# A change to a kernel

A Trainium2 kernel in raw Bass. Each change is traced through the code before it is run; then its result is given, and at the end why.

## The inputs

From the reference program:

~~~python
D_MODEL = 1024
BATCH = 1
SEQ = 512
DEPTH = 2
HEAD_DIM = 64
D_RNN = D_MODEL // 2
H_RNN = D_RNN // HEAD_DIM
RNN_BLOCK = D_RNN // H_RNN
CONV_W = 4
RG_C = 8.0
H_FOX = (D_MODEL // 2) // HEAD_DIM
FOX_W = H_FOX * HEAD_DIM
H_SB = D_MODEL // HEAD_DIM
SB_W = H_SB * HEAD_DIM
D_FF = 11 * D_MODEL // 4
Q_BLOCK = 128
RMS_EPS = 1e-6
N_EVEN = (DEPTH + 1) // 2
N_ODD = DEPTH // 2
HY_IN = 2 * D_RNN + 3 * FOX_W + H_FOX
HY_MIX = D_RNN + FOX_W
DEPTH_2 = 1
GRID_W = 64
CTX_LEN = 256
CHUNK = 128
RET_HEADS = 4
RET_DK = 128
RET_DV = 128
ML_HEADS = 4
ML_DH = 128
RET_W = RET_HEADS * RET_DK
RET_VW = RET_HEADS * RET_DV
ML_W = ML_HEADS * ML_DH
N_ML_GATES = 4 * ML_HEADS
FFN_HIDDEN = -((-8 * D_MODEL) // (3 * 256)) * 256
ROPE_BASE = 10000.0
EPS = 1e-6
IN_WIDTHS = (RET_W, RET_W, RET_VW, RET_VW, ML_W, ML_W, ML_W, ML_W, N_ML_GATES, D_MODEL, D_MODEL)
IN_COLS = sum(IN_WIDTHS)
_drawn_inputs = setup_inputs
def setup_inputs(seed=0):
    out = dict(first_inputs(seed))
    for name, value in second_inputs(seed + 1).items():
        if name != "x":
            out[name + "_2"] = value
    return out
def setup_inputs(seed=0):
    import zlib
    import numpy as np
    out = dict(_drawn_inputs(seed))
    spreads = {}
    factors = {'rg_gate_b': 8.0,
     'fox_qk_norm': 4.487,
     'b_ada_2': 2.796,
     'norm1_gain_2': 7.507,
     'norm2_gain_2': 8.0,
     'final_gain_2': 2.834}
    for name, (base, spread) in spreads.items():
        noise = np.random.default_rng([zlib.crc32(name.encode()), seed]).standard_normal(out[name].shape)
        drawn = base * np.exp(spread * noise) if base else spread * noise
        out[name] = __import__('jax').numpy.asarray(drawn.astype(out[name].dtype))
    for name, factor in factors.items():
        out[name] = (out[name] * factor).astype(out[name].dtype)
    return out
~~~

## The kernel

This version passes the check below. Parts that the changes do not touch are left out, as marked.

~~~python
from contextlib import ExitStack
import numpy as np
import concourse.bass as bass
from concourse import mybir
P = 128
D, S, SC = 1024, 512, 256
KT = D // P
FF = 2816
FT = FF // P
UNIT = 2048
UC = 256
FOXH, SBH, HD = 8, 16, 64
NH = 4
TB = S // P
# ... lines 15 to 27 left out
FFN_IN, FFN_OUT = 22, 12
FFN_UNITS = FFN_IN + FFN_OUT
FFN_CHUNKS = (8, 8, 6)
U_FFN = [0, 49, 83, 133, 209]
U_HY, U_HYO, U_SB, U_SBO, U_B2, U_B2O = 34, 45, 117, 129, 167, 205
N_UNITS = 243
class Tally:
    def __init__(self, sem):
        self.sem, self.n = sem, 0
    def up(self, k=1):
        self.n += k
        return self.sem, k
    def now(self):
# ... lines 41 to 50 stand in the diff
    ("rg", "feat", 2), ("mo", "feat", 2)) for i in range(k)]
V_CTX, V_RET, V_PREP, V_ML = 9, 15, 19, 22
UP_VISITS = [v for h in range(2) for v in [("feat", (n, i)) for n in ("br", "bm") for i in range(2)] + [("up", (n, h)) for n in ("ret", "ml")]]
# ... lines 54 to 57 left out
N_NORM = {"ffn0": 0, "mix0": 1, "ffn1": 2, "ffn2": 3, "mix1": 4, "ffn3": 5, "norm1": 6, "norm2": 7, "final": 8}
N_LATE = 6
FFN_NORM = ("ffn0", "ffn1", "ffn2", "ffn3", "norm2")
def build(nc, A):
    ctx = ExitStack()
    with ctx:
        def sb(name, shape, dt=F32):
# ... lines 65 to 70 left out
        PS = ctx.enter_context(nc.psum_tensor("PS", [P, 8, 512], F32))
        XT = sb("XT", [P, KT, S])
        HH, HL = sb("HH", [P, KT, S], F32R), sb("HL", [P, KT, S], F32R)
        RAW = [sb(f"RAW{s}", [P, UNIT]) for s in range(2)]
# ... lines 75 to 79 left out
        SQT, SSACC, RINV = sb("SQT", [P, 2, S]), sb("SSACC", [P, S]), sb("RINV", [P, S])
        HT = sb("HT", [P, 2, S])
        SPT = sb("SPT", [P, 8, 12])
# ... lines 83 to 85 left out
        RCOL = sb("RCOL", [P, TB])
# ... lines 87 to 92 left out
        GH, GL, ADAW, ACC = ff["GH"], ff["GL"], ff["ADAW"], ff["ACC"]
# ... lines 94 to 97 left out
        sbm = layout("sbm", [("Q", [P, 8, S], F32), ("K", [P, 8, S], F32), ("V", [P, TB, D], F32), ("E", [P, 2, 1280], F32),
                             ("SH", [P, 2, 1280], F32R), ("SL", [P, 2, 1280], F32R), ("W", [P, 2, 1280], F32), ("TRI", [P, P], F32R),
                             ("NONE", [P, P], F32R), ("MASK", [P, P], F32R), ("EYE", [P, P], F32R)])
# ... lines 101 to 103 left out
        sby = layout("sby", [("YH", [P, 8, S], F32R), ("YL", [P, 8, S], F32R)])
# ... lines 105 to 108 left out
        b2 = layout("b2", lead + [("ROPE", [P, 2, S], F32), ("SW", [P, 2, S], F32), ("HOLE", [P, 2 * KT, SC], F32), ("CT", [P, KT, SC], F32)])
# ... lines 110 to 125 left out
        raw_loaded = [sem(f"raw_loaded{s}") for s in range(2)]
        T = {n: Tally(sem(n)) for n in (
            "vec_in", "small_in", "x_upd", "const_in", "ada_in", "ada_step", "ada_mm", "ada_mod", "mod_ready", "small", "act_step", "dve_step", "pool_step",
# ... lines 129 to 135 stand in the diff
            "rt_e", "rt_x", "rt_m", "rt_qx", "rt_q", "rt_ce", "rt_ks", "rt_st", "rt_stc", "rt_s", "rt_sm", "rt_o", "rt_out",
# ... lines 137 to 140 left out
        T["cond_ready"] = Tally(sem("cond_ready"))
# ... lines 142 to 148 stand in the diff
        Y0 = {"hy": 0, "sb": 8, "b2": 16}
        OFF = {0: 0, 1: 512, 3: 896, 2: 1024}
        def zs(h):
            return PS[:, 3 * (h % 2):3 * (h % 2) + 3, :].rearrange("p b c -> p (b c)")
# ... lines 153 to 161 left out
        DSUM = mw["KS"][:, :, :, :].rearrange("p a b c -> p (a b c)")
# ... lines 163 to 168 stand in the diff
            if k < V_RET:
# ... lines 170 to 177 left out
        @block.sync
# ... lines 179 to 184 stand in the diff
                sp.dma_start(dst[:, :, 64:P], src[:, :, P:P + 64]).then_inc(raw_loaded[slot], 16)
# ... lines 186 to 197 stand in the diff
            u1 = U_B2 + len(B2_UNITS)
            with sp.Fori(0, (N_UNITS - u1) // 2) as i:
                for s in range(2):
                    sp.wait_ge(T["w_lo"].sem, 2 * i + (u1 + s - 1))
                    load((u1 + s) % 2, 2 * i + (u1 + s))
            for t in range(0, KT, 2):
                sp.wait_ge(T["ht_ready"].sem, 8 * (N_NORM["final"] - N_LATE) + t + 2)
                sp.dma_start(A["out"][:, t:t + 2, :], XT[:, t:t + 2, :]).then_inc(*T["out_stored"].up(16))
            sp.wait_ge(*T["out_stored"].now())
        @block.gpsimd
        def _(pool):
            def const(dst, src):
                pool.dma_start(dst, src).then_inc(*T["const_in"].up(16))
            def conditioning(f):
                def half(u, h):
                    pool.dma_start(ADAW[:, :], A["w_ada"][u, :, 1024 * h:1024 * h + 1024]).then_inc(*T["ada_in"].up(16))
# ... lines 214 to 225 left out
            pool.wait_ge(T["visit_done"].sem, U_HY)
# ... lines 227 to 231 left out
            pool.wait_ge(T["visit_done"].sem, U_FFN[1])
# ... lines 233 to 235 left out
            pool.wait_ge(T["visit_done"].sem, U_SB)
            for n, (name, src) in enumerate((("TRI", "c_tri"), ("NONE", "c_negones"), ("MASK", "c_strict"))):
                const(sbm["W"][:, 0, P * n:P * n + P], A[src])
            pool.wait_ge(T["visit_done"].sem, U_FFN[3] + 1)
            const(b2["CT"][:, :, :], A["ctx"])
            pool.wait_ge(T["visit_done"].sem, U_B2)
            const(b2["ROPE"][:, :, :], A["c_rope"])
            pool.wait_ge(T["rope_done"].sem, 8)
            pool.wait_ge(T["visit_done"].sem, U_B2 + V_RET)
# ... lines 245 to 250 left out
        def _(act):
            st, sm = T["act_step"], T["small"]
            def split_hi(slot, free):
                if free is not None:
                    act.wait_ge(T["visit_done"].sem, free)
                act.activation(WH[slot][:, :], RAW[slot][:, :], ACT.Copy).then_inc(*T["w_hi"].up())
            def split(u):
# ... lines 258 to 270 stand in the diff
                act.activation(dst, src, ACT.Ln, scale=1.0 / width, bias=EPSC[:, 0:1]).then_inc(*st.up())
                act.wait_ge(*st.now())
                return act.activation(dst, dst, ACT.Exp, scale=-0.5)
            def inverse(m):
                logs_table()
                act.wait_ge(T["ss_sum"].sem, m + 1)
                root_inverse(RINV[:, :], PS[:, 4, :], D).then_inc(*T["rms_ready"].up())
            def high_x(name, t):
                act.activation(HH[:, t, :], XT[:, t, :], ACT.Copy, scale=gain_of(name, t)).then_inc(*T["hh_ready"].up())
            def norm(m, shift=None):
                inverse(m)
                if m != N_NORM["final"]:
                    high_parts(m, shift, 0, KT)
# ... lines 284 to 291 left out
            def ffn(n, shift=None, lead=None, tail=None, aside=None):
                u0, v0, m_ = U_FFN[n], U_FFN[n], N_NORM[FFN_NORM[n]]
# ... lines 294 to 301 left out
                def pair(i, first):
# ... lines 303 to 310 left out
                    if not late:
                        act.wait_ge(T["visit_done"].sem, 2 * i + v0 + 1)
# ... lines 313 to 317 left out
                with act.Fori(1, FFN_IN // 2) as i:
                    pair(i, False)
# ... lines 320 to 330 stand in the diff
                    act.wait_ge(T["ss_acc"].sem, 4 * i + (8 * (r + 1) + 2 * j))
                    act.wait_ge(T["x_upd"].sem, 4 * i + (X0 + 8 * r + 2 * j + 2))
                    for m in range(2 * (then is not None)):
                        high_x(then, 4 * i + (2 * j + m))
                    for m in range(2):
                        act.activation(SQT[:, m, :], XT[:, 4 * i + 2 * j + m, :], ACT.Square).then_inc(*T["sq_ready"].up())
                if loop:
                    with act.Fori(0, 2) as i:
                        group(i, 0)
                        group(i, 1)
                else:
                    for i in range(2):
                        group(i, 0)
                        group(i, 1)
            def feat(dst, i, b, func=ACT.Copy, scale=1.0):
# ... lines 346 to 348 left out
            def tok(dst, i, b, blocks=TB, scale=1.0):
# ... lines 350 to 382 left out
                act.wait_ge(T["evac"].sem, 4 if t0 < 4 else 6)
# ... lines 384 to 386 left out
                        act.wait_ge(T["qk_ss"].sem, t - 1)
# ... lines 388 to 391 left out
                    act.wait_ge(T["qk_ss"].sem, t + 1)
                    if t >= 2:
                        act.wait_ge(T["qk_norm"].sem, t - 1)
# ... lines 395 to 398 left out
                act.wait_ge(T["evac"].sem, 7 + i)
# ... lines 400 to 432 left out
            act.wait_ge(T["f_abs"].sem, 1)
# ... lines 434 to 442 left out
            act.wait_ge(T["c_ready"].sem, 1)
# ... lines 444 to 476 left out
            def sb_logs(h):
                E = sbm["E"][:, h % 2, :]
                act.wait_ge(T["sb_z"].sem, h + 1)
                if h >= 2:
                    act.wait_ge(T["sb_sl"].sem, h - 1)
                act.activation(E, zs(h)[:, 0:1280], ACT.Abs).then_inc(*st.up())
                act.wait_ge(*st.now())
                act.activation(E, E, ACT.Exp, scale=-1.0).then_inc(*st.up())
                act.wait_ge(*st.now())
                act.activation(E, E, ACT.Ln, bias=1.0).then_inc(*T["sb_ln"].up())
            def sb_weights(h):
                act.wait_ge(T["sb_tri"].sem, h + 1)
# ... lines 489 to 517 stand in the diff
                for t in range(KT):
# ... lines 519 to 530 left out
                            act.wait_ge(T["visit_done"].sem, U_FFN[3] + FFN_IN + 10)
# ... lines 532 to 537 left out
            def take(k):
                (name, i), b = B2_VISITS[k][1], bank(k)
                act.wait_ge(T["visit_done"].sem, U_B2 + k + 1)
                if name in ("rq", "rk"):
                    scale = P ** -0.5 if name == "rk" else 1.0
# ... lines 543 to 681 left out
        def _(dve):
            st, sm = T["dve_step"], T["small"]
            def split_lo(slot, u):
                dve.wait_ge(T["w_hi"].sem, u + 1)
# ... lines 686 to 692 stand in the diff
                ins.then_inc(*st.up())
                dve.wait_ge(*st.now())
            def low_x(m, name, t):
                dve.wait_ge(T["hh_ready"].sem, t + (8 * m + 1))
                dve.scalar_tensor_tensor(HL[:, t, :], XT[:, t, :], gain_of(name, t), f32(HH[:, t, :]), ALU.mult, ALU.subtract)\
                    .then_inc(*T["h_ready"].up())
            def norm(m, gain, shift=None):
                dve.wait_ge(T["rms_ready"].sem, m + 1)
                final = m == N_NORM["final"]
                def scaled(kt):
                    dst = XT[:, kt, :] if final else HT[:, kt % 2, :]
# ... lines 704 to 713 left out
                def tiles(k0, k1):
# ... lines 715 to 721 left out
                return tiles
            def sum_square(count, slot):
                dve.wait_ge(T["sq_ready"].sem, count + 1)
                dve.wait_ge(T["ss_acc"].sem, count)
# ... lines 726 to 732 stand in the diff
                    last = dve.tensor_scalar(dst[:, t0 + t, UC * i:UC * i + UC], PS[:, b + t // 2, UC * (t % 2):UC * (t % 2) + UC],
                                             RCOL[:, t0 + t:t0 + t + 1], None, ALU.mult)
                return last
# ... lines 736 to 753 left out
            def ffn(n, gain=None, shift=None, scale=0.5, lead=None, tail=None, aside=None):
                u0, m_ = U_FFN[n], N_NORM[FFN_NORM[n]]
# ... lines 756 to 760 left out
                        dve.wait_ge(T["rms_ready"].sem, m_ + 1)
                    if not first or n:
                        dve.wait_ge(T["g_mul"].sem, 2 * i + 22 * n)
                    dve.wait_ge(T["visit_done"].sem, 2 * i + (u0 + 1))
# ... lines 765 to 772 left out
                            dve.wait_ge(T["visit_done"].sem, 2 * i + u0 + 2)
# ... lines 774 to 804 left out
                with dve.Fori(ADA_PER, FFN_IN // 2) as i:
                    pair(i, False, False)
# ... lines 807 to 826 stand in the diff
                    dve.wait_ge(st.sem, cleared)
                    for m in range(2):
                        sum_square(4 * i + (8 * (r + 1) + 2 * j + m), m)
                if loop:
                    with dve.Fori(0, 2) as i:
                        group(i, 0)
                        group(i, 1)
                else:
                    for i in range(2):
                        group(i, 0)
                        group(i, 1)
# ... lines 838 to 841 left out
            a, e, u, l, d, t, la, sp = (SPT[:, k, :] for k in range(8))
# ... lines 843 to 869 left out
                step(dve.tensor_scalar(QKG[:, 0:1], col("qk", 0), HD ** -0.5, None, ALU.mult))
                step(dve.tensor_copy(QKG[:, 1:2], col("qk", 1)))
                dve.tensor_copy(col("ml_b", 1, rows=100)[64:100, :], col("ml_b", 1, rows=36)).then_inc(*T["mlb_in"].up())
            ffn(0, lead=start_sums)
            XC, R, I, UP = hy["XC"], hy["R"], hy["I"], hy["UP"]
# ... lines 875 to 898 left out
                dve.wait_ge(T["qk_rms"].sem, t + 1)
                dve.scalar_tensor_tensor(dst, dst, QKG[:, t // 4:t // 4 + 1], HT[:, t % 2, :], ALU.mult, ALU.mult).then_inc(*T["qk_norm"].up())
            def take(k):
                (name, i), b = HY_VISITS[k][1], hy_bank(k)
                dve.wait_ge(T["visit_done"].sem, U_HY + k + 1)
# ... lines 904 to 913 left out
            dve.wait_ge(T["rms_ready"].sem, N_NORM["mix0"] + 1)
# ... lines 915 to 919 left out
            dve.wait_ge(T["evac"].sem, 2)
# ... lines 921 to 959 left out
            dve.wait_ge(T["evac"].sem, 9)
            step(dve.tensor_scalar(F0, F0, col("fox_b", rows=8), None, ALU.add))
            dve.scalar_tensor_tensor(F1, F0, -1.0, F0, ALU.mult, ALU.max).then_inc(*T["f_abs"].up())
# ... lines 963 to 968 left out
            dve.wait_ge(T["f_ln"].sem, 1)
            step(dve.scalar_tensor_tensor(F0, F0, 0.0, F1, ALU.min, ALU.subtract))
            dve.tensor_tensor_scan(C[0:8, :], F2, F0, 0.0, ALU.mult, ALU.add).then_inc(*T["c_ready"].up())
            take(10)
            dve.wait_ge(T["c_hi"].sem, 1)
            dve.tensor_tensor(hy["CH"][:, 1, :], C, f32(hy["CH"][:, 0, :]), ALU.subtract).then_inc(*T["c_lo"].up())
            for m in range(4):
                dve.wait_ge(T["y_hi"].sem, m + 1)
                dve.tensor_tensor(HY_YL[m], XC[:, m, :], f32(HY_YH[m]), ALU.subtract).then_inc(*T["y_ready"].up())
# ... lines 978 to 990 left out
            def out_low(y, hi, lo, src):
                dve.wait_ge(T["y_hi"].sem, y)
                dve.tensor_tensor(lo, src, f32(hi), ALU.subtract).then_inc(*T["y_ready"].up())
# ... lines 994 to 1005 left out
            for k, (g, lo, j) in enumerate((("norm1", 8, 0), ("norm1", 8, 1), ("norm2", 32, 0))):
                ins = dve.scalar_tensor_tensor(CSC[:, k, :], MOD[:, lo:lo + 8, j], 1.0, col(g, 0, 8), ALU.add, ALU.mult)
                if k < 2:
# ... lines 1009 to 1058 stand in the diff
                    dve.wait_ge(T["csq"].sem, t_ + 1)
# ... lines 1060 to 1091 left out
                            dve.wait_ge(T["evac"].sem, ev(k))
# ... lines 1093 to 1099 left out
            dve.wait_ge(T["evac"].sem, ev(V_RET - 1))
# ... lines 1101 to 1217 left out
            dve.wait_ge(T["evac"].sem, ev(V_UP - 1))
# ... lines 1219 to 1235 left out
                        dve.wait_ge(T["y_hi"].sem, 16 + t + 1)
                        y = b2["RQ" if t < 4 else "MQ"][:, t % 4, :]
                        dve.tensor_tensor(po["YL"][:, t, :], y, f32(po["YH"][:, t, :]), ALU.subtract).then_inc(*T["y_ready"].up())
# ... lines 1239 to 1244 left out
                dve.wait_ge(T["evac"].sem, ev(k + 3))
# ... lines 1246 to 1249 left out
                    dve.wait_ge(T["visit_done"].sem, U_B2 + k + 5)
                    dve.tensor_tensor(HT[:, m % 2, :], PS[:, 4 + m, :], po["BG"][:, m, :], ALU.mult).then_inc(*T["up_c"].up())
                def products_ml(m):
                    dve.wait_ge(T["visit_done"].sem, U_B2 + k + 6)
# ... lines 1254 to 1279 left out
        def _(pe):
# ... lines 1281 to 1286 left out
            def feature_major(slot, xh, xl, banks, tokens=S, k0=0, n=KT, start=True, stop=True, width=UC, ready=None, by=None, m0=0,
                              w0=0):
                wh, wl = (w[slot][:, :].rearrange("p (k c) -> p k c", c=width) for w in (WH, WL))
                for k in range(n):
                    if ready is not None:
                        pe.wait_ge(by or T["h_ready"].sem, ready + k + 1)
                    for m, b in enumerate(banks):
                        c = slice(P * (m0 + m), P * (m0 + m) + P)
                        last = three(PS[:, b, 0:tokens], wh[:, w0 + k, c], wl[:, w0 + k, c], tile(xh, k0 + k, tokens), tile(xl, k0 + k, tokens),
                                     start and k == 0, stop and k == n - 1)
                return last
            def token_major(slot, xh, xl, b, blocks, t0=0):
                wh, wl = (w[slot][:, :].rearrange("p (k c) -> p k c", c=UC) for w in (WH, WL))
                for t in range(blocks):
                    out = PS[:, b + t // 2, UC * (t % 2):UC * (t % 2) + UC]
                    c = slice(P * (t0 + t), P * (t0 + t) + P)
                    for k in range(KT):
                        last = three(out, xh[:, k, c], xl[:, k, c], wh[:, k, :], wl[:, k, :], k == 0, k == KT - 1)
                return last
            def norm(m):
                pe.wait_ge(T["ss_acc"].sem, 8 * (m + 1))
                pe.matmul(PS[:, 4, :], ONES[:, :], SSACC[:, :], start=True, stop=True).then_inc(*T["ss_sum"].up())
            def rms_columns(b):
                for t in range(TB):
                    last = pe.matmul(PS[:, b, t:t + 1], RINV[:, P * t:P * t + P], IDENT[:, 0:1], start=True, stop=True)
                last.then_inc(*T["rcol_mm"].up())
            def ffn(n, aside=None):
                m = N_NORM[FFN_NORM[n]]
                u0, late = U_FFN[n], m < N_LATE
# ... lines 1316 to 1327 left out
                def pair(i, first, carry):
                    for s, banks in ((0, (0, 1)), (1, (2, 3))):
                        pe.wait_ge(T["w_lo"].sem, 2 * i + (u0 + s + 1))
                        if not first:
                            pe.wait_ge(T["g_mul" if s else "a_ready" if late else "silu_ready"].sem, 2 * i + 22 * n)
                        feature_major((u0 + s) % 2, HH, HL, banks, ready=8 * m if first and s == 0 else None)\
                            .then_inc(*T["visit_done"].up())
# ... lines 1335 to 1339 left out
                with pe.Fori(1, ADA_PER) as i:
# ... lines 1341 to 1348 stand in the diff
                        pe.wait_ge(T["w_lo"].sem, 2 * len(chunks) * i + (u + 1))
                        if g0 is not None:
# ... lines 1351 to 1357 stand in the diff
                            aside(len(chunks) * (2 * i + j) + c)
                if loop:
                    with pe.Fori(0, 2) as i:
# ... lines 1361 to 1369 stand in the diff
                    last = feature_major(u % 2, HH, HL, (b,) if kind == "gates" else (b, b + 1), ready=ready)
                elif kind == "cgates":
                    last = feature_major(u % 2, hc["HCH"], hc["HCL"], (b,), tokens=SC)
                elif kind == "tok":
                    last = token_major(u % 2, HH, HL, b, TB)
                else:
                    last = token_major(u % 2, hc["HCH"], hc["HCL"], b, 2)
                last.then_inc(*T["visit_done"].up())
# ... lines 1378 to 1381 left out
                    pe.wait_ge(T["evac"].sem, EV["hy"] + k - 1)
# ... lines 1383 to 1391 left out
                    pe.wait_ge(T["qk_sq"].sem, t + 1)
                    if t >= 2:
                        pe.wait_ge(T["qk_rms"].sem, t - 1)
# ... lines 1395 to 1397 left out
                    pe.wait_ge(T["rms_ready"].sem, N_NORM["mix0"] + 1)
# ... lines 1399 to 1416 left out
            pe.wait_ge(T["evac"].sem, EV["sb"])
# ... lines 1418 to 1429 left out
            def values(out_bank, h, v, probs, widths):
                r = slice(64 * (h % 2), 64 * (h % 2) + 64)
                for j in range(TB):
                    last = pe.matmul(PS[r, out_bank, P * j:S], v[:, j, HD * h:HD * h + HD], probs(j), start=j == 0, stop=True,
                                     skip_group_check=True)
                return last
            pe.wait_ge(T["qk_norm"].sem, 8)
            pe.wait_ge(T["c_lo"].sem, 1)
            pe.wait_ge(T["fx_const"].sem, 1)
            fox_scores(0)
            for h in range(FOXH):
# ... lines 1441 to 1451 left out
                if h >= 4 and h % 2 == 0:
                    pe.wait_ge(T["y_ready"].sem, 4 + h // 2 - 1)
                values(6 + h // 2 % 2, h, hy["V"], lambda j: hy["PT"][:, h % 2, j, 0:S - P * j], None).then_inc(*T["fx_o"].up())
            pe.wait_ge(T["y_ready"].sem, 8)
# ... lines 1456 to 1494 stand in the diff
                    for j in range(i, TB):
                        w = S - P * j
                        o = OFF[i] + P * (j - i)
                        for part in ("SH", "SL"):
# ... lines 1499 to 1526 stand in the diff
                    pe.matmul(PS[:, 0, 0:SC], ONES[:, :], SSC, start=True, stop=True).then_inc(*T["css_sum"].up())
            ffn(3, context)
# ... lines 1529 to 1537 left out
                    pe.wait_ge(T["rms_ready"].sem, N_NORM["norm1"] + 1)
                elif k >= 4:
                    pe.wait_ge(T["evac"].sem, ev(k - 4 if k < V_RET else k - 1 if V_ML <= k < V_UP else k - 2))
# ... lines 1541 to 1545 left out
            pe.wait_ge(T["evac"].sem, ev(V_RET - 1))
# ... lines 1547 to 1626 left out
                    pe.wait_ge(T["evac"].sem, ev(v - (1 if v >= V_ML else 2)))
                    pe.wait_ge(T["w_lo"].sem, u + 1)
# ... lines 1629 to 1633 left out
            pe.wait_ge(T["evac"].sem, ev(V_ML - 1))
# ... lines 1635 to 1665 left out
                pe.wait_ge(T["evac"].sem, ev(V_UP + 6 * i + 3))
                for s in range(2):
                    u = U_B2 + V_UP + 6 * i + 4 + s
                    pe.wait_ge(T["w_lo"].sem, u + 1)
                    pe.wait_ge(T["y_ready"].sem, 20 + 4 * s)
# ... lines 1671 to 1677 left out
            residual(RES["b2"], U_B2O, (8,), po["MH"], po["ML"], False, tiles=T["m_ready"].sem)
# ... lines 1679 to 1733 left out
    hy, b2, out = g["hy_w_in"][0], g["w_in_2"][0], {}
    out["w_ada"] = np.stack(_columns(g["w_ada_2"][0], 0, 6 * D))
    ffn = [_ffn_units(g["ffn_w_in"][l, k], g["ffn_w_out"][l, k]) for l in range(2) for k in range(2)]
# ... lines 1737 to 1790 left out
    arrays, A = {}, {}
    for name, a in _pack(inputs).items():
        arrays["in_" + name] = a
        A[name] = nc.dram_tensor("in_" + name, a.shape, F32, kind="ExternalInput").ap()
# ... lines 1795 to 1798 left out
~~~

## The check

Each version is built for the chip and then run in the instruction-level simulator with its race detector on. The run must end, and the outputs must be finite and agree with the reference within bounds. A version can fail by a data race, a semaphore race, a deadlock, NaN or inf, wrong values, a read of memory that it has not written, or a refusal by the build. The simulator fills memory that was never written with NaN and refuses most reads of bytes that still belong to an earlier tile.

## Change 1, to the kernel above

~~~diff
--- before.py
+++ after.py
@@ -41,10 +41,23 @@
         return self.sem, self.n
 HY_VISITS = ([("feat", (n, i)) for n in ("u", "q", "k", "gate") for i in range(2)] + [("gates", ("f", 0))]
              + [("tok", ("v", i)) for i in range(2)])
-SB_VISITS = [(kind, (n, i)) for i in range(4) for n, kind in (("q", "feat"), ("k", "feat"), ("v", "tok"))]
-def sb_halves(h):
-    v = 3 * (h // 4) + 3
-    return [[(v, 0), (v, 1)], [(v + 1, 0)], [(v + 1, 1), (v + 2, 0)], [(v + 2, 1)]][h % 4] if v < len(SB_VISITS) else []
+SB_LOADS = [("qk", 0), ("v", 0), ("qk", 1), ("qk", 2), ("v", 1), ("qk", 3), ("qk", 4), ("v", 2), ("qk", 5), ("qk", 6), ("v", 3), ("qk", 7)]
+SB_STEPS = [step for q in range(8) for step in (("q", q), ("k", q), ("v", q))]
+SB_AHEAD = [[3], [4, 5], [6], [7, 8], [9], [10, 11], [12], [13]]
+def sb_slot(k):
+    return int(SB_LOADS[k][0] == "qk") if k < len(SB_LOADS) else (k + 1) % 2
+def sb_before(k):
+    return max([j + 1 for j in range(min(k, len(SB_LOADS))) if sb_slot(j) == sb_slot(k)], default=k - 1)
+def sb_load_of(n):
+    kind, q = SB_STEPS[n]
+    return SB_LOADS.index(("v", q // 2) if kind == "v" else ("qk", q))
+def sb_ends(n):
+    kind, q = SB_STEPS[n]
+    return kind == "k" or kind == "v" and q % 2 == 1
+def sb_done(k):
+    return sum(sb_ends(n) for n in range(1 + max(n for n in range(len(SB_STEPS)) if sb_load_of(n) == k)))
+def sb_bank(n):
+    return {0: 0, 1: 1, 4: 6}.get(n, 7)
 B2_VISITS = [(kind, (n, i)) for n, kind, k in (
     ("crk", "ctok", 2), ("crv", "ctok", 2), ("cmk", "ctok", 2), ("cmv", "ctok", 2), ("cmg", "cgates", 1),
     ("rk", "feat", 2), ("rq", "feat", 2), ("rv", "tok", 2), ("mg", "gates", 1), ("mk", "feat", 2), ("mv", "tok", 2), ("mq", "feat", 2),
@@ -129,7 +142,7 @@
             "w_hi", "w_lo", "visit_done", "evac", "sq_ready", "ss_acc", "ss_sum", "rms_ready", "ht_ready", "hh_ready",
             "h_ready", "rcol_mm", "rcol_ready", "a_ready", "silu_ready", "g_scaled", "g_mul", "gelu_ready", "gh_ready", "g_ready", "out_stored",
             "xc_ready", "rg_mm", "rg_sig", "rg_at", "rg_b2", "rg_sq", "y_f32", "y_hi", "y_ready", "up_clear",
-            "qk_sq", "qk_ss", "qk_rms", "qk_norm", "f_abs", "f_ln", "c_ready", "c_hi", "c_lo", "fx_const", "sb_const", "sb_sl", "sb_half", "sb_half_out",
+            "qk_sq", "qk_ss", "qk_rms", "qk_norm", "f_abs", "f_ln", "c_ready", "c_hi", "c_lo", "fx_const", "sb_const", "sb_sl", "sb_half", "sb_taken", "qk_in",
             "fx_s", "fx_max", "fx_exp", "fx_p", "fx_t", "fx_pt", "fx_o",
             "sb_z", "sb_ln", "sb_tri", "sb_exp", "sb_o",
             "csq", "css_acc", "css_sum", "crms", "cht", "chh", "ch_ready", "rope_sw", "rope_done",
@@ -142,7 +155,7 @@
         block = ctx.enter_context(nc.Block())
         V0 = {"hy": U_HY, "sb": U_SB, "b2": U_B2}
         EV = {"hy": 0, "sb": len(HY_VISITS)}
-        EV["b2"] = EV["sb"] + len(SB_VISITS)
+        EV["b2"] = EV["sb"]
         def ev(k):
             return EV["b2"] + 1 + k - sum(kind == "up" for kind, _ in B2_VISITS[:k])
         RES = {"ffn0": 0, "hy": 1, "ffn1": 2, "ffn2": 3, "sb": 4, "ffn3": 5, "b2": 6, "ffn4": 7}
@@ -163,6 +176,12 @@
         WM = (ml["W0"], ml["W1"])
         def C0N(k):
             return ml["C0"][:, k // 2, 256 * (k % 2):256 * (k % 2) + 256]
+        def raw_need(u):
+            return 16 * (u // 2 + 1) + (32 if u % 2 else -32) * (u >= U_SBO)
+        def sb_raw(k):
+            return 16 * ((U_SB + 1 - sb_slot(k)) // 2 + sum(sb_slot(j) == sb_slot(k) for j in range(k + 1)))
+        def out_bank(r, g, m):
+            return (7, 0, 4, 5, 6, 7, 4, 5)[2 * g + m] if r == 4 else 4 + 2 * (g % 2) + m
         def hy_bank(k):
             return 2 * k if k < 4 else 4 + 2 * (k % 2)
         def bank(k):
@@ -179,6 +198,12 @@
         def _(sp):
             def load(slot, unit):
                 sp.dma_start(RAW[slot][:, :], A["weights"][unit]).then_inc(raw_loaded[slot], 16)
+            def load_pair(slot, unit, half):
+                dst = RAW[slot][:, :].rearrange("p (k c) -> p k c", c=UC)
+                for m in range(2):
+                    src = A["weights"][unit + m].rearrange("p (k c) -> p k c", c=UC)
+                    sp.dma_start(dst[:, :, P * m:P * m + P], src[:, :, P * half:P * half + P])\
+                        .then_inc(*(T["qk_in"].up(16) if m == 0 else (raw_loaded[slot], 16)))
             def load_gates(slot, unit):
                 dst, src = (t.rearrange("p (k c) -> p k c", c=UC) for t in (RAW[slot][:, :], A["weights"][unit]))
                 sp.dma_start(dst[:, :, 0:64], src[:, :, 0:64]).then_inc(*T["gates_in"].up(16))
@@ -186,12 +211,26 @@
             sp.dma_start(XT[:, :, :], A["x"]).then_inc(*T["x_upd"].up(16))
             load(0, 0)
             load(1, 1)
-            with sp.Fori(0, (U_B2 - 3) // 2) as i:
+            with sp.Fori(0, (U_SB - 3) // 2) as i:
                 for s in range(2):
                     sp.wait_ge(T["w_lo"].sem, 2 * i + s + 1)
                     load(s, 2 * i + s + 2)
-            sp.wait_ge(T["w_lo"].sem, U_B2 - 2)
-            load((U_B2 - 1) % 2, U_B2 - 1)
+            sp.wait_ge(T["w_lo"].sem, U_SB - 2)
+            load((U_SB - 1) % 2, U_SB - 1)
+            for k, (kind, q) in enumerate(SB_LOADS):
+                before = sb_before(k)
+                sp.wait_ge(T["w_lo"].sem, U_SB + before if before > 0 else U_SB - 1 + k)
+                if kind == "v":
+                    load(0, U_SB + 3 * q + 2)
+                else:
+                    load_pair(1, U_SB + 3 * (q // 2), q % 2)
+            for u in (U_SBO, U_SBO + 1):
+                sp.wait_ge(T["w_lo"].sem, U_SBO)
+                load(u % 2, u)
+            with sp.Fori(0, (U_B2 - U_SBO - 2) // 2) as i:
+                for s in range(2):
+                    sp.wait_ge(T["w_lo"].sem, 2 * i + (U_SBO + s + 1))
+                    load((U_SBO + s) % 2, 2 * i + (U_SBO + s + 2))
             for k, unit in enumerate(B2_UNITS):
                 sp.wait_ge(T["w_lo"].sem, U_B2 + k - 1)
                 (load_gates if "gates" in B2_VISITS[k][0] else load)((U_B2 + k) % 2, U_B2 + unit)
@@ -258,13 +297,26 @@
                 if u < N_UNITS:
                     if u in GATE_UNITS:
                         act.wait_ge(T["gates_in"].sem, 16 * GATE_UNITS.index(u) + 16)
-                    act.wait_ge(raw_loaded[u % 2], 16 * (u // 2 + 1))
+                    if U_SB <= u < U_SBO:
+                        sb_split(u - U_SB)
+                        return
+                    act.wait_ge(raw_loaded[u % 2], raw_need(u))
                     split_hi(u % 2, u - 1 if u >= 2 else None)
+            def sb_split(k):
+                kind, q = SB_LOADS[k]
+                if kind == "qk":
+                    act.wait_ge(T["qk_in"].sem, 16 * q + 16)
+                act.wait_ge(raw_loaded[sb_slot(k)], sb_raw(k))
+                before = sb_before(k)
+                split_hi(sb_slot(k), U_SB + sb_done(before - 1) if before > 0 else U_SB - 1 + k)
             def split_at(base, per, i, off):
                 u = base + off
+                if isinstance(i, int):
+                    split(u + per * i)
+                    return
                 free = per * i + (base + off - 1)
-                act.wait_ge(raw_loaded[u % 2], per * 8 * i + 16 * (u // 2 + 1))
-                split_hi(u % 2, free if not isinstance(free, int) or free > 0 else None)
+                act.wait_ge(raw_loaded[u % 2], per * 8 * i + raw_need(u))
+                split_hi(u % 2, free)
             def logs_table():
                 act.preload_act_table_set("natural_log_exp_and_others")
             def root_inverse(dst, src, width):
@@ -320,11 +372,11 @@
                 high_g(FFN_IN // 2 - 1)
                 if tail:
                     tail()
-                residual(RES[f"ffn{n}"], u0 + FFN_IN, 3, n < 3, ("mix0", "ffn2", "mix1", None, None)[n], aside)
-            def residual(r, u0, chunks, loop, then=None, aside=None):
+                residual(RES[f"ffn{n}"], u0 + FFN_IN, 3, n < 2, ("mix0", "ffn2", "mix1", None, None)[n], aside)
+            def residual(r, u0, chunks, loop, then=None, aside=None, ahead=0):
                 def group(i, j):
                     for c in range(chunks):
-                        if not (isinstance(i, int) and u0 + chunks * (2 * i + j) + c + 1 >= N_UNITS):
+                        if not isinstance(i, int) or ahead < u0 + chunks * (2 * i + j) + c + 1 < N_UNITS:
                             split_at(u0, 2 * chunks, i, chunks * j + c + 1)
                         if aside:
                             aside(chunks * (2 * i + j) + c)
@@ -489,29 +541,26 @@
                 if h == 0:
                     act.wait_ge(*T["sb_const"].now())
                 if h >= 2:
-                    act.wait_ge(T["sb_o"].sem, h - 1)
+                    act.wait_ge(T["sb_o"].sem, h // 2)
                 act.activation(sbm["W"][:, h % 2, :], zs(h)[:, 0:1280], ACT.Exp).then_inc(*T["sb_exp"].up())
-            def sb_out(h):
-                if h % 2:
-                    act.wait_ge(T["sb_o"].sem, h + 1)
-                    act.activation(sby["YH"][:, h // 2, :], PS[:, 6, :], ACT.Copy).then_inc(*T["y_hi"].up())
-            split(U_SB + 1)
+            def sb_out(q):
+                act.wait_ge(T["sb_o"].sem, q + 1)
+                act.activation(sby["YH"][:, q, :], PS[:, 6, :], ACT.Copy).then_inc(*T["y_hi"].up())
+            sb_split(1)
             inverse(N_NORM["mix1"])
-            split(U_SB + 2)
-            split(U_SB + 3)
+            sb_split(2)
             logs_table()
-            sb_logs(0)
-            for h in range(SBH):
-                if h + 1 < SBH:
-                    sb_logs(h + 1)
-                sb_weights(h)
-                for k, s in sb_halves(h):
-                    if s == 0:
-                        split(U_SB + k + 1)
-                if h >= 1:
-                    sb_out(h - 1)
-            sb_out(SBH - 1)
-            residual(RES["sb"], U_SBO, 1, True, "ffn3")
+            for q in range(SBH // 2):
+                sb_logs(2 * q)
+                sb_logs(2 * q + 1)
+                if q:
+                    sb_out(q - 1)
+                for k in SB_AHEAD[q]:
+                    split(U_SB + k)
+                sb_weights(2 * q)
+                sb_weights(2 * q + 1)
+            sb_out(SBH // 2 - 1)
+            residual(RES["sb"], U_SBO, 1, False, "ffn3", ahead=U_SBO + 1)
             def context_squares():
                 act.wait_ge(T["const_in"].sem, 16 * 8)
                 act.wait_ge(T["g_ready"].sem, 22 * 4)
@@ -686,7 +735,7 @@
                 dve.tensor_tensor(WL[slot][:, :], RAW[slot][:, :], f32(WH[slot][:, :]), ALU.subtract).then_inc(*T["w_lo"].up())
             def split(u):
                 if u < N_UNITS:
-                    split_lo(u % 2, u)
+                    split_lo(sb_slot(u - U_SB) if U_SB <= u < U_SBO else u % 2, u)
             def split_at(base, per, i, off):
                 split_lo((base + off) % 2, per * i + (base + off))
             def step(ins):
@@ -726,7 +775,7 @@
                 dve.tensor_tensor(SSACC[:, :], SSACC[:, :], SQT[:, slot, :], ALU.add).then_inc(*T["ss_acc"].up())
             def rms_columns():
                 dve.wait_ge(T["rcol_mm"].sem, T["rcol_ready"].n + 1)
-                dve.tensor_copy(RCOL[:, :], PS[:, 2 if T["rcol_ready"].n == 0 else 7, 0:TB]).then_inc(*T["rcol_ready"].up())
+                dve.tensor_copy(RCOL[:, :], PS[:, 2 if T["rcol_ready"].n == 0 else 5, 0:TB]).then_inc(*T["rcol_ready"].up())
                 dve.wait_ge(*T["rcol_ready"].now())
             def over_rms(dst, i, b, t0, blocks):
                 for t in range(blocks):
@@ -807,20 +856,20 @@
                 gated(FFN_IN // 2 - 1)
                 if tail:
                     tail()
-                residual(RES[f"ffn{n}"], u0 + FFN_IN, 3, n < 3, scale, ("mix0", "ffn2", "mix1", None, None)[n], aside)
-            def residual(r, u0, chunks, loop, scale, then=None, aside=None):
+                residual(RES[f"ffn{n}"], u0 + FFN_IN, 3, n < 2, scale, ("mix0", "ffn2", "mix1", None, None)[n], aside)
+            def residual(r, u0, chunks, loop, scale, then=None, aside=None, ahead=0):
                 dve.memset(SSACC[:, :], 0.0).then_inc(*st.up())
                 cleared = st.n
                 def group(i, j):
                     for c in range(chunks):
-                        if not (isinstance(i, int) and u0 + chunks * (2 * i + j) + c + 1 >= N_UNITS):
+                        if not isinstance(i, int) or ahead < u0 + chunks * (2 * i + j) + c + 1 < N_UNITS:
                             split_at(u0, 2 * chunks, i, chunks * j + c + 1)
                         if aside:
                             aside(chunks * (2 * i + j) + c)
                     dve.wait_ge(T["visit_done"].sem, 2 * chunks * i + (u0 + chunks * (j + 1)))
                     for m in range(2):
                         t = 4 * i + 2 * j + m
-                        dve.scalar_tensor_tensor(XT[:, t, :], PS[:, 4 + 2 * j + m, :], scale if isinstance(scale, float) else scale(t),
+                        dve.scalar_tensor_tensor(XT[:, t, :], PS[:, out_bank(r, 2 * i + j if isinstance(i, int) else j, m), :], scale if isinstance(scale, float) else scale(t),
                                                  XT[:, t, :], ALU.mult, ALU.add).then_inc(*T["x_upd"].up())
                     for m in range(2 * (then is not None)):
                         low_x(N_NORM[then], then, 4 * i + (2 * j + m))
@@ -1009,50 +1058,53 @@
                     step(ins)
             ins.then_inc(*T["mod_ready"].up())
             dve.wait_ge(*T["mod_ready"].now())
-            def take_half(k, s, b=None):
-                name, i = SB_VISITS[k][1]
-                if s or b is not None:
-                    dve.wait_ge(T["visit_done"].sem, U_SB + k + 1)
+            def take_step(n):
+                (kind, q), b = SB_STEPS[n], sb_bank(n)
+                if sb_ends(n):
+                    dve.wait_ge(T["visit_done"].sem, U_SB + sum(sb_ends(j) for j in range(n + 1)))
                 else:
-                    dve.wait_ge(T["sb_half"].sem, k - 2)
-                if name == "v":
-                    last = over_rms(sbm["V"], i, 7 if b is None else b, 2 * s, 2)
+                    dve.wait_ge(T["sb_half"].sem, sum(not sb_ends(j) for j in range(n + 1)))
+                if kind == "v":
+                    last = over_rms(sbm["V"], q // 2, b, 2 * (q % 2), 2)
                 else:
-                    last = dve.scalar_tensor_tensor(sbm[name.upper()][:, 2 * i + s, :], PS[:, 7 if b is None else b, :],
-                                                    HD ** -0.5 if name == "q" else 1.0, RINV[:, :], ALU.mult, ALU.mult)
-                if s:
-                    last.then_inc(*T["evac"].up())
-                elif b is None:
-                    last.then_inc(*T["sb_half_out"].up())
-            for k in range(3):
-                split(U_SB + k + 1)
-                if k == 0:
-                    dve.wait_ge(T["rms_ready"].sem, N_NORM["mix1"] + 1)
-                if k == 2:
-                    rms_columns()
-                take_half(k, 0, 2 * k)
-                take_half(k, 1, 2 * k + 1)
-            def sb_soft(h):
+                    last = dve.scalar_tensor_tensor(sbm[kind.upper()][:, q, :], PS[:, b, :], HD ** -0.5 if kind == "q" else 1.0, RINV[:, :],
+                                                    ALU.mult, ALU.mult)
+                last.then_inc(*T["sb_taken"].up())
+            split(U_SB + 1)
+            dve.wait_ge(T["rms_ready"].sem, N_NORM["mix1"] + 1)
+            take_step(0)
+            take_step(1)
+            rms_columns()
+            split(U_SB + 2)
+            take_step(2)
+            def sb_soft(h, between=None):
                 E = sbm["E"][:, h % 2, :]
                 dve.wait_ge(T["sb_ln"].sem, h + 1)
                 if h >= 2:
                     dve.wait_ge(T["sb_tri"].sem, h - 1)
                 step(dve.scalar_tensor_tensor(E, zs(h)[:, 0:1280], 0.0, E, ALU.max, ALU.add))
                 step(dve.tensor_copy(sbm["SH"][:, h % 2, :], E))
+                if between is not None:
+                    take_step(between)
                 dve.tensor_tensor(sbm["SL"][:, h % 2, :], E, f32(sbm["SH"][:, h % 2, :]), ALU.subtract).then_inc(*T["sb_sl"].up())
-            def sb_low(h):
-                if h % 2:
-                    out_low(9 + h // 2, sby["YH"][:, h // 2, :], sby["YL"][:, h // 2, :], PS[:, 6, :])
-            for h in range(SBH):
-                sb_soft(h)
-                for k, s in sb_halves(h):
-                    take_half(k, s)
-                    if s == 0:
-                        split(U_SB + k + 1)
-                if h >= 1:
-                    sb_low(h - 1)
-            sb_low(SBH - 1)
-            residual(RES["sb"], U_SBO, 1, True, 1.0, "ffn3")
+            def sb_low(q):
+                out_low(9 + q, sby["YH"][:, q, :], sby["YL"][:, q, :], PS[:, 6, :])
+            for q in range(SBH // 2):
+                ahead = [U_SB + k for k in SB_AHEAD[q]]
+                n = 3 * q + 3 if q + 1 < SBH // 2 else None
+                sb_soft(2 * q, n)
+                sb_soft(2 * q + 1)
+                if q:
+                    sb_low(q - 1)
+                for u in ahead[:-1]:
+                    split(u)
+                if n:
+                    take_step(n + 1)
+                split(ahead[-1])
+                if n:
+                    take_step(n + 2)
+            sb_low(SBH // 2 - 1)
+            residual(RES["sb"], U_SBO, 1, False, 1.0, "ffn3", ahead=U_SBO + 1)
             def context_squares():
                 step(dve.memset(SSC, 0.0))
                 for t_ in range(KT):
@@ -1341,8 +1393,8 @@
                     pair(i, False, carries)
                 with pe.Fori(ADA_PER, FFN_IN // 2) as i:
                     pair(i, False, False)
-                residual(RES[f"ffn{n}"], u0 + FFN_IN, FFN_CHUNKS, GH, GL, n < 3, 22 * n, aside=aside)
-            def residual(r, u0, chunks, xh, xl, loop, g0=None, tiles=None, aside=None):
+                residual(RES[f"ffn{n}"], u0 + FFN_IN, FFN_CHUNKS, GH, GL, n < 2, 22 * n, aside=aside)
+            def residual(r, u0, chunks, xh, xl, loop, g0=None, tiles=None, aside=None, g_from=0):
                 def group(i, j):
                     for c, n in enumerate(chunks):
                         u = u0 + len(chunks) * j + c
@@ -1351,7 +1403,7 @@
                             pe.wait_ge(T["g_ready"].sem, g0 + sum(chunks[:c + 1]))
                         if c == 0:
                             pe.wait_ge(T["x_upd"].sem, 4 * i + (X0 + 8 * r + 2 * j - 2))
-                        feature_major(u % 2, xh, xl, (4 + 2 * j, 5 + 2 * j), k0=sum(chunks[:c]), n=n, start=c == 0,
+                        feature_major(u % 2, xh, xl, [out_bank(r, 2 * i + j if isinstance(i, int) else j, m) for m in range(2)], k0=sum(chunks[:c]), n=n, start=c == 0,
                                       ready=0 if tiles is not None and u == u0 and isinstance(i, int) and i == 0 else None, by=tiles,
                                       stop=c == len(chunks) - 1).then_inc(*T["visit_done"].up())
                         if aside:
@@ -1361,9 +1413,8 @@
                         group(i, 0)
                         group(i, 1)
                 else:
-                    for i in range(2):
-                        group(i, 0)
-                        group(i, 1)
+                    for g in range(g_from, 4):
+                        group(g // 2, g % 2)
             def project(u, kind, b, ready=None):
                 pe.wait_ge(T["w_lo"].sem, u + 1)
                 if kind in ("feat", "gates"):
@@ -1456,39 +1507,31 @@
             residual(RES["hy"], U_HYO, (8,), HY_YH, HY_YL, True)
             ffn(1)
             ffn(2)
-            for k in range(3):
-                if k == 2:
-                    pe.wait_ge(T["rms_ready"].sem, N_NORM["mix1"] + 1)
-                    rms_columns(7)
-                project(U_SB + k, SB_VISITS[k][0], 2 * k, 8 * N_NORM["mix1"] if k == 0 else None)
-                if k == 0:
-                    norm(N_NORM["mix1"])
-            pe.wait_ge(T["rcol_ready"].sem, 2)
-            pe.wait_ge(T["sb_const"].sem, 1)
-            def half(k, s):
-                u = U_SB + k
-                if s == 0:
-                    pe.wait_ge(T["w_lo"].sem, u + 1)
-                    pe.wait_ge(T["evac"].sem, EV["sb"] + k)
+            def proj(n):
+                (kind, q), k, b = SB_STEPS[n], sb_load_of(n), sb_bank(n)
+                first = kind == "q" or kind == "v" and q % 2 == 0
+                if first:
+                    pe.wait_ge(T["w_lo"].sem, U_SB + k + 1)
+                if n >= 3:
+                    pe.wait_ge(T["sb_taken"].sem, n if b == 7 else n - 1)
+                if kind == "v":
+                    last = token_major(sb_slot(k), HH, HL, b, 2, t0=2 * (q % 2))
                 else:
-                    pe.wait_ge(T["sb_half_out"].sem, k - 2)
-                if SB_VISITS[k][0] == "feat":
-                    last = feature_major(u % 2, HH, HL, (7,), m0=s)
-                else:
-                    last = token_major(u % 2, HH, HL, 7, 2, t0=2 * s)
-                last.then_inc(*T["visit_done" if s else "sb_half"].up())
-            def sb_scores(h):
-                r = slice(64 * (h % 2), 64 * (h % 2) + 64)
-                if h % 4 == 0:
-                    pe.wait_ge(T["evac"].sem, EV["sb"] + 3 * (h // 4) + (2 if h else 3))
-                if h >= 2:
-                    pe.wait_ge(T["sb_exp"].sem, h - 1)
+                    last = feature_major(sb_slot(k), HH, HL, (b,), m0=int(kind == "k"), ready=8 * N_NORM["mix1"] if n == 0 else None)
+                last.then_inc(*T["visit_done" if sb_ends(n) else "sb_half"].up())
+            def sb_scores(q):
+                pe.wait_ge(T["sb_taken"].sem, 3 * q + 2)
+                if q:
+                    pe.wait_ge(T["sb_exp"].sem, 2 * q)
                 for i in (0, 1, 3, 2):
-                    last = pe.matmul(zs(h)[:, OFF[i]:OFF[i] + S - P * i], sbm["K"][r, h // 2, P * i:P * i + P], sbm["Q"][r, h // 2, P * i:S],
-                                     start=i != 3, stop=True, skip_group_check=True)
-                for i in range(TB):
-                    last = pe.matmul(zs(h)[:, OFF[i]:OFF[i] + P], sbm["EYE"][:, :], sbm["MASK"][:, :], start=False, stop=True, skip_group_check=True)
-                last.then_inc(*T["sb_z"].up())
+                    for h in (2 * q, 2 * q + 1):
+                        r = slice(64 * (h % 2), 64 * (h % 2) + 64)
+                        pe.matmul(zs(h)[:, OFF[i]:OFF[i] + S - P * i], sbm["K"][r, q, P * i:P * i + P], sbm["Q"][r, q, P * i:S],
+                                  start=i != 3, stop=True, skip_group_check=True)
+                for h in (2 * q, 2 * q + 1):
+                    for i in range(TB):
+                        last = pe.matmul(zs(h)[:, OFF[i]:OFF[i] + P], sbm["EYE"][:, :], sbm["MASK"][:, :], start=False, stop=True, skip_group_check=True)
+                    last.then_inc(*T["sb_z"].up())
             def sb_logs(h):
                 pe.wait_ge(T["sb_sl"].sem, h + 1)
                 for i in range(TB):
@@ -1499,28 +1542,54 @@
                             last = pe.matmul(zs(h)[:, o:o + w], sbm["TRI" if i == j else "NONE"][:, :], sbm[part][:, h % 2, OFF[j]:OFF[j] + w],
                                              start=False, stop=True, skip_group_check=True)
                 last.then_inc(*T["sb_tri"].up())
-            def sb_values(h):
-                pe.wait_ge(T["sb_exp"].sem, h + 1)
-                if h % 4 == 0:
-                    pe.wait_ge(T["evac"].sem, EV["sb"] + 3 * (h // 4) + 3)
-                if h >= 2 and h % 2 == 0:
-                    pe.wait_ge(T["y_ready"].sem, 8 + h // 2)
-                values(6, h, sbm["V"], lambda j: sbm["W"][:, h % 2, OFF[j]:OFF[j] + S - P * j], None).then_inc(*T["sb_o"].up())
-            sb_scores(0)
-            for h in range(SBH):
-                halves = sb_halves(h)
-                if h + 1 < SBH:
-                    sb_scores(h + 1)
-                for k, s in halves[:1]:
-                    half(k, s)
-                sb_logs(h)
-                for k, s in halves[1:]:
-                    half(k, s)
-                if h >= 1:
-                    sb_values(h - 1)
-            sb_values(SBH - 1)
-            pe.wait_ge(T["y_ready"].sem, 16)
-            residual(RES["sb"], U_SBO, (8,), sby["YH"], sby["YL"], True)
+            def sb_values(q):
+                pe.wait_ge(T["sb_exp"].sem, 2 * q + 2)
+                pe.wait_ge(T["sb_taken"].sem, 6 * (q // 2) + 6)
+                if q:
+                    pe.wait_ge(T["y_ready"].sem, 8 + q)
+                for j in range(TB):
+                    for h in (2 * q, 2 * q + 1):
+                        last = pe.matmul(PS[64 * (h % 2):64 * (h % 2) + 64, 6, P * j:S], sbm["V"][:, j, HD * h:HD * h + HD],
+                                         sbm["W"][:, h % 2, OFF[j]:OFF[j] + S - P * j], start=j == 0, stop=True, skip_group_check=True)
+                last.then_inc(*T["sb_o"].up())
+            def first_out(m, k0, k1):
+                pe.wait_ge(T["y_ready"].sem, 8 + k1)
+                return feature_major(U_SBO % 2, sby["YH"], sby["YL"], (out_bank(RES["sb"], 0, m),), k0=k0, n=k1 - k0, w0=k0, m0=m,
+                                     start=k0 == 0, stop=k1 == KT)
+            proj(0)
+            norm(N_NORM["mix1"])
+            proj(1)
+            pe.wait_ge(T["rms_ready"].sem, N_NORM["mix1"] + 1)
+            rms_columns(5)
+            proj(2)
+            pe.wait_ge(T["rcol_ready"].sem, 2)
+            pe.wait_ge(T["sb_const"].sem, 1)
+            for q in range(SBH // 2):
+                tail = q + 1 == SBH // 2
+                sb_scores(q)
+                if tail:
+                    pe.wait_ge(T["w_lo"].sem, U_SBO + 1)
+                    pe.wait_ge(T["sb_taken"].sem, 24)
+                    first_out(0, 0, 3)
+                else:
+                    proj(3 * q + 3)
+                if q:
+                    sb_values(q - 1)
+                if tail:
+                    first_out(0, 3, 6)
+                else:
+                    proj(3 * q + 4)
+                sb_logs(2 * q)
+                sb_logs(2 * q + 1)
+                if not tail:
+                    proj(3 * q + 5)
+            pe.wait_ge(T["sb_exp"].sem, SBH - 1)
+            first_out(1, 0, 7)
+            sb_values(SBH // 2 - 1)
+            first_out(0, 6, 7)
+            first_out(0, 7, 8)
+            first_out(1, 7, 8).then_inc(*T["visit_done"].up())
+            residual(RES["sb"], U_SBO, (8,), sby["YH"], sby["YL"], False, g_from=1)
             def context(c):
                 if c == 0:
                     pe.wait_ge(T["css_acc"].sem, 8)
~~~

### Trace

1. Hunks in order.
- The tables `SB_LOADS`, `SB_STEPS`, `SB_AHEAD`, `sb_*` replace `SB_VISITS`.
- Semaphores `sb_taken` and `qk_in` replace `sb_half_out`; `EV["b2"]` loses the SB visits.
- `raw_need`, `sb_raw` and `out_bank` are new.
- SP gets `load_pair` and a new load order into RAW0/RAW1.
- ACT gets `sb_split`, an int path in `split_at`, `ahead` in `residual`, and a pairwise head loop.
- DVE reads RCOL's bank as 5, gains `take_step`, and interleaves steps with `sb_soft`.
- PE gets `proj`, paired scores and values, `first_out`, and `g_from=1`.
- ffn2 and the SB residual become unrolled.

2. Do the RAW counts meet? SB has 12 loads: 8 qk in slot 1, 4 v in slot 0. Before U_SB=117, slot 1 had 58 loads and slot 0 had 59; `(U_SB + 1 - sb_slot(k)) // 2` gives 58 and 59. A pair adds 16 to `raw_loaded[1]` and 16 to `qk_in`, and ACT waits for both. Unit 131 needs 16·66+32 = 1088; slot 1 has then received 58+8+2 = 68 loads, which is 1088. Even units need 32 less, since slot 0 had 4 loads rather than 6. The counts agree.

3. Can SP overwrite RAW early? The first loop ends at unit 115 and unit 116 follows at w_lo 115. k=0 waits 116 (unit 115 lowered, slot 1); k=1 waits 117 (unit 116, slot 0); k=2 waits 118; k=3 has `sb_before` 3 and waits 120. Units 129 and 130 wait 129, when all twelve loads are lowered. The last loop has 18 trips: 131 waits 130, and the last load is 166 = U_B2-1. Only one load per slot is in flight, so neither semaphore mixes two loads.

4. Can ACT overwrite WH that PE still reads? `sb_ends` holds for every k and odd v, 12 in all, so visit_done goes 117 to 129. k=2 waits 118 (k0 done), k=3 waits 119, k=4 (v1 over v0) waits 120, the visit of step v1. k=11 waits for qk6's k step, 127. Unit 129 waits 128, qk7's k step; unit 130 waits 129, the last v. WL follows through `w_hi`. Every split is issued once and in order: 0 from the ffn2 residual (105+6·1+6 = 117, slot 111%2 = 1), 1 and 2 explicitly, 3 to 13 from `SB_AHEAD`, then 131 to 133 because `ahead` is 130.

5. Is a pair loaded as it is read? Columns 0:128 of each k come from the q unit U_SB+3(q//2), columns 128:256 from the k unit, both at half q%2. `m0=int(kind == "k")` selects the same halves. V uses unit U_SB+3q+2, tokens `t0=2*(q%2)`, and `over_rms` writes column block q//2, two blocks in one bank. The values match.

6. Start-up: proj(0) writes bank 0, norm bank 4, proj(1) bank 1, `rms_columns(5)` bank 5, proj(2) bank 7. Banks 4 to 7 were last read by ffn2's residual; norm waits for ss_acc, which follows through `sq_ready` and `x_upd`. DVE copies RCOL from bank 5 too, since its count is then 1. zs(1) covers banks 3 to 5, and PE waits `rcol_ready` 2 first, with rms_ready covering bank 4. Banks 0 and 1 are released by sb_taken 2.

7. First trip, does it hang? PE: scores(0), proj(3) (w_lo 120, taken 3), proj(4) in bank 6 (taken 3), logs(0). DVE `sb_soft(0, 3)` waits for sb_half 3, raised by proj(3), already ahead of logs(0). proj(5) waits taken 5; DVE gives it after soft(1), needing only visit 119 from proj(4). ACT split 3 waits the same 119. The trip closes.

8. Trip q=3: proj(12) needs load 6, w_lo 124, lowered in q=2. ACT split 7 waits 123 (proj(11)), split 8 waits 124 (proj(13)); proj(13) waits taken 13, from soft(6). DVE lowers 7, takes 13, lowers 8, takes 14. proj(14) needs load 7, w_lo 125, lowered before take 13. values(2) waits taken 12 and y_ready 11, which sb_low(2) of this trip gives after sb_o 3.

9. That last count looks circular: sb_o 3 comes from values(2) itself. Correction: values(q-1) is called with argument 2, so it waits 8+2 = 10, given by sb_low(1) in trip q=2. No cycle.

10. Bank 6: step 4's projection uses it once, and values(0) waits taken 6. Later values wait for the previous sb_low, which follows sb_out through `y_hi`; so ACT and DVE do not read the bank together either. Even and odd heads land in different quadrants, so each j=0 start clears only its own bits, as the Trainium skill's PSUM page puts the zero region at bank × quadrants.

11. Do paired scores collide across row tiles? That page forbids two row tiles in one bank at once. For each i, even heads use banks 0, 1, 1, 2 and odd heads 3, 4, 4, 5, so no bank is shared. i=3 without start lands beside i=1 in columns whose bits are clear. Reuse of zs waits sb_exp 2q; W reuse waits `h // 2` in sb_o, now one count per pair; SH reuse waits sb_tri.

12. Last trip: proj(22) and proj(23) belong to q=6; unit 129 is lowered between takes 22 and 23. PE then has w_lo 130 and taken 24. `first_out(0,0,3)` opens bank 7, last read by take 23, with y_ready 11. `first_out(0,3,6)` needs y_ready 14, from sb_low(5) in q=6. `first_out(1,0,7)` starts bank 0 after sb_exp 15, when head 14's zs is finished, and needs y_ready 15: sb_low(6) needs sb_o 7, issued by values(6) earlier. ACT's split(130) needs visit 129, already given. values(7) then waits sb_exp 16. The tails need y_ready 16, and visit_done becomes 130. Both accumulations keep their own bank and one start.

13. Residual: g0 is read from banks 7 and 0 at visit 130. g1 writes 4, 5 after sb_exp 16 released zs(15). g2 writes 6, 7 after x_upd of g0 (the +2 wait) and y_ready 16. g3 reuses 4, 5 after the +4 wait. DVE uses the same `out_bank` index. ffn3's first pair writes bank 0 after h_ready, whose `low_x` follows g0's two updates. visit_done ends at 133 = U_FFN[3].

14. Leftover waits: evac no longer rises in SB and `EV["b2"]` equals `EV["sb"]`, so `ev` shifts alike. y_hi and y_ready still gain 8, so later constants 16 and 20 hold. The changed Fori bodies contain no `now()`. Lines such as `tile`, `three` and the layouts are left out; their use with `sby` is unchanged.

15. Forecast: every traced wait has a single producing count that arrives, and no fault was met. The riskiest access is `first_out(1, 0, 7)` writing bank 0 while the last heads are in flight; `pe.wait_ge(T["sb_exp"].sem, SBH - 1)` closes it. A pass is expected, with some doubt left for unseen lines.

Verdict before the run: it passes the check (chance of passing: 88 in 100).

### Result

The version passed the check. It also gave the right result on a Trainium2 chip.

## Why change 1 passed

A near version deadlocked:

~~~text
DeadlockException: Deadlock detected!
simulate(): machine quiescent with 10 timeline(s) still parked — deadlock:
  Core 0: ACT waits for SP, SP waits for DVE, DVE waits for ACT.
  The program has branches, so an instruction said to be still to come may never run.
  Core 0: ACT is stuck at I-1338 (EventSemaphore, just before kernel.py:295): raw_loaded1 (Sem101) is 944 and must be >= 960. SP I-91 (DMACopy, kernel.py:205) would add 16, but comes 1 instruction after I-90, where SP is stuck; 17 more instructions would add to it.
[cut]
~~~

From that version to this one:

~~~diff
--- before.py
+++ after.py
@@ -180,5 +180,5 @@
             return 16 * (u // 2 + 1) + (32 if u % 2 else -32) * (u >= U_SBO)
         def sb_raw(k):
-            return 16 * ((U_SB + sb_slot(k)) // 2 + sum(sb_slot(j) == sb_slot(k) for j in range(k + 1)))
+            return 16 * ((U_SB + 1 - sb_slot(k)) // 2 + sum(sb_slot(j) == sb_slot(k) for j in range(k + 1)))
         def out_bank(r, g, m):
             return (7, 0, 4, 5, 6, 7, 4, 5)[2 * g + m] if r == 4 else 4 + 2 * (g % 2) + m
~~~

The easiest place to break is the switch from units alternating between slots to `SB_LOADS` (8 in slot 1, 4 in slot 0). `split_hi` may read RAW only after the right load, so `sb_raw` must equal the slot's true count.

Units 0 to 116 put 59 loads in slot 0 and 58 in slot 1. `(U_SB + 1 - sb_slot(k)) // 2` gives those, since U_SB is 117. For k=0 the wait is 16·(58+1) = 944, which the first pair supplies through `(raw_loaded[slot], 16)`.

The near version's `(U_SB + sb_slot(k)) // 2` swaps the two: 59 for slot 1, so k=0 waits for 960. Its message reads `raw_loaded1 (Sem101) is 944 and must be >= 960`. The next slot-1 load is k=2, which SP holds until `w_lo` is 118, that is until k=0 is lowered. DVE lowers it only after ACT's `w_hi`. That is the cycle ACT, SP, DVE; that I-90 and I-91 are the two copies of k=2's pair is likely.

By the same swap slot 0 would wait for 944 at k=1, already met by unit 116's load, so ACT could read RAW0 early (not run).

The rule comes from the code and the message: a wait must be met by a count that can arrive before the load it holds back.

The trace in hindsight. Step 2 decided it: 58 and 59 earlier loads, then 944 for k=0 follows. Recounted, 1088 for unit 131 is also right (58+8+2 = 68 loads), as are step 3's 116, 117, 118 and 120.

Step 8 is false where it says values(2) waits "y_ready 11, which sb_low(2) of this trip gives". The wait is 8+2 = 10, from `sb_low(1)` in trip q=2; step 9 corrects this.

The result settles the doubt over unseen lines that steps 14 and 15 leave, for the simulator. The chip run separately gave the right result. Step 14 rested on the left-out `tile`, `three` and layouts.

To carry over. When loads stop alternating between two buffers, recount for each buffer the loads made before the switch, parity included, and check the first wait after it against the load that must satisfy it.
